# A change to a kernel

A Trainium2 kernel in raw Bass. Each change is traced through the code before it is run; then its result is given, and at the end why.

## The inputs

From the reference program:

~~~python
D_MODEL = 2048
BATCH = 1
SEQ = 256
DEPTH = 2
CHUNK = 64
N_MIXERS = 2
N_A = (DEPTH + 1) // 2
N_B = DEPTH // 2
RMS_EPS = 1e-6
A_HEAD = 64
A_HEADS = D_MODEL // A_HEAD
A_DECAY_LORA = max(32, int(round(1.8 * D_MODEL ** 0.5 / 32)) * 32)
A_AAA_LORA = max(32, int(round(1.8 * D_MODEL ** 0.5 / 32)) * 32)
A_MV_LORA = max(32, int(round(1.3 * D_MODEL ** 0.5 / 32)) * 32)
A_GATE_LORA = max(32, int(round(0.6 * D_MODEL ** 0.8 / 32)) * 32)
A_GN_EPS = A_HEAD * 1e-5
B_HEADS = 16
B_HEAD_DIM = 128
B_KV_RANK = 512
B_IDX_HEADS = 8
B_IDX_DIM = 128
TOPK_MAX = 256
Q_BLOCK = 128
B_Q_W = B_HEADS * B_HEAD_DIM
B_QI_W = B_IDX_HEADS * B_IDX_DIM
B_IN_W = B_Q_W + B_KV_RANK + B_QI_W + B_IDX_DIM + B_IDX_HEADS
B_SCALE = B_HEAD_DIM ** -0.5
B_IDX_W_SCALE = (B_IDX_HEADS ** -0.5) * (B_IDX_DIM ** -0.5)
D_FF = ((8 * D_MODEL // 3 + 255) // 256) * 256
kernel_name = 'hybrid_rwkv7_dsa_adaln_encoder'
~~~

The reference program's inputs, by name, type and shape:

~~~text
x: float32 [1, 256, 2048]
c: float32 [1, 2048]
ada_w: float32 [2, 2048, 12288]
ada_b: float32 [2, 12288]
a_mu: float32 [1, 6, 2048]
a_w_rkv: float32 [1, 3, 2048, 2048]
a_w0: float32 [1, 2048]
a_w1: float32 [1, 2048, 96]
a_w2: float32 [1, 96, 2048]
a_a0: float32 [1, 2048]
a_a1: float32 [1, 2048, 96]
a_a2: float32 [1, 96, 2048]
a_v0: float32 [0, 2048]
a_v1: float32 [0, 2048, 64]
a_v2: float32 [0, 64, 2048]
a_g1: float32 [1, 2048, 256]
a_g2: float32 [1, 256, 2048]
a_k_k: float32 [1, 2048]
a_k_a: float32 [1, 2048]
a_r_k: float32 [1, 32, 64]
a_ln_w: float32 [1, 2048]
a_ln_b: float32 [1, 2048]
a_w_o: float32 [1, 2048, 2048]
b_w_in: float32 [1, 2048, 3720]
b_kv_norm: float32 [1, 512]
b_kidx_norm: float32 [1, 128]
b_w_uk: float32 [1, 16, 128, 512]
b_w_uv: float32 [1, 16, 512, 128]
b_w_o: float32 [1, 2048, 2048]
f_w1: float32 [2, 2048, 5632]
f_w3: float32 [2, 2048, 5632]
f_w2: float32 [2, 5632, 2048]
final_norm: float32 [2048]
~~~

## The kernel

This version passes the check below. Parts that the changes do not touch are left out, as marked.

~~~python
from contextlib import ExitStack
import concourse.bass as bass
from concourse import mybir
P = 128
T = 256
D = 2048
KT = D // P
FF = 5632
FT = FF // P
HD = 64
C = 64
NC = T // C
COLS = 256
UK = 4
UNIT = UK * COLS
RAW, SPL = 8, 4
EARLY = 8
# ... lines 18 to 25 left out
ATT_SCALE = 128 ** -0.5
# ... lines 27 to 45 left out
class Evac:
    has_pool = False
    def __init__(self, prog):
        self.p = prog
        self.c0 = prog.cgs
        self.small = prog.small
    def dve_start(self, dve):
        pass
    def act(self, act, i, g, used):
        self.small_out(act, i, g, used)
    def small_out(self, act, i, g, used):
        p = self.p
        act.wait_ge(p.s("unit_used"), i * 8 + used)
        act.wait_ge(p.s(f"group_taken{g}"), i + (self.c0 + 1))
        p.nc.scalar.activation(self.small[:, g], p.ps[:, 2 * g:2 * g + 2, T:2 * T], ACT.Copy).then_inc(p.s(f"small_out{g}"), 1)
    def halves_added(self, dve, i, g, out):
        p = self.p
        dve.wait_ge(p.s(f"small_out{g}"), i + (self.c0 + 1))
        p.nc.vector.tensor_tensor(out, p.ps[:, 2 * g:2 * g + 2, 0:T], self.small[:, g], ADD).then_inc(p.s(f"group_taken{g}"), 1)
class Normed:
# ... lines 66 to 71 stand in the diff
    def pe_head(self, pe):
        self.p.sum_squares(pe, self.n0)
# ... lines 74 to 79 stand in the diff
        if k >= 4:
            dve.wait_ge(p.s("act_ready"), self.a0 + k - 3)
        at = 16 * self.scale + k
        p.nc.vector.scalar_tensor_tensor(p.nt[:, k % 4, :], p.x[:, k, :], p.mod[:, at:at + 1], p.rstd[:], MUL,
                                         MUL).then_inc(p.s("normed"), 1)
    def high(self, act, k):
        p = self.p
        act.wait_ge(p.s("normed"), self.t0 + k + 1)
        at = 16 * self.shift + k
        p.nc.scalar.activation(p.act_hi[:, k, :], p.nt[:, k % 4, :], ACT.Identity, bias=p.mod[:, at:at + 1]).then_inc(p.s("act_hi"), 1)
    def low(self, dve, k):
        p = self.p
        dve.wait_ge(p.s("act_hi"), self.a0 + k + 1)
        at = 16 * self.shift + k
        p.nc.vector.scalar_tensor_tensor(p.act_lo[:, k, :], p.nt[:, k % 4, :], p.mod[:, at:at + 1],
                                         p.act_hi[:, k, :].bitcast(F32), ADD, SUB).then_inc(p.s("act_ready"), 1)
class Mixed:
    def __init__(self, prog, mu, dst):
        self.p, self.mu, self.hi, self.lo = prog, mu, dst[:, :, 0, :], dst[:, :, 1, :]
        self.m0, self.a0 = prog.mixes, KT * prog.acts
        prog.mixes += KT
        prog.acts += 1
    def pe_head(self, pe):
        pass
    def act_head(self, act):
        self.m1(act, 0, 0)
    def dve_head(self, dve):
        pass
    def m1(self, act, k, c):
# ... lines 109 to 111 left out
        p.nc.scalar.activation(p.m1[:, c % 2:c % 2 + 1, :], p.hpad[:, bass.ds(k, 1), 1:T + 1], ACT.Copy,
                               scale=p.omu[:, bass.ds(k + 16 * self.mu, 1)]).then_inc(p.s("mix_m1"), 1)
    def mix(self, dve, k, c, out):
        p = self.p
        dve.wait_ge(p.s("mix_m1"), k + (self.m0 + 1))
        p.nc.vector.scalar_tensor_tensor(out, p.hpad[:, bass.ds(k, 1), 0:T], p.pv[:, bass.ds(k + (PV_MU + 16 * self.mu), 1)],
                                         p.m1[:, c % 2:c % 2 + 1, :], MUL, ADD).then_inc(p.s("mixed"), 1)
    def copy(self, act, k, c):
        p = self.p
        act.wait_ge(p.s("mixed"), k + (self.m0 + 1))
        p.nc.scalar.activation(self.hi[:, bass.ds(k, 1), :], p.mixf[:, c:c + 1, :], ACT.Copy).then_inc(p.s("act_hi"), 1)
    def first(self, dve, k):
        if k >= 4:
            dve.wait_ge(self.p.s("act_ready"), self.a0 + k - 3)
        self.mix(dve, k, k, self.p.mixf[:, k % 4:k % 4 + 1, :])
    def high(self, act, k):
        if k < KT - 1:
            self.m1(act, k + 1, k + 1)
        self.copy(act, k, k % 4)
    def low(self, dve, k, c=None):
        p = self.p
        c = k % 4 if c is None else c
# ... lines 134 to 139 stand in the diff
        for b in range(2):
            self.copy(act, i * 4 + (2 * g + b), 2 * g + b)
    def beside_dve(self, dve, i, g):
        for b in range(2):
            k = i * 4 + (2 * g + b)
            dve.wait_ge(self.p.s("act_ready"), k + (self.a0 - 3))
            self.mix(dve, k, b, self.p.mixf[:, 2 * g + b:2 * g + b + 1, :])
        for b in range(2):
            self.low(dve, i * 4 + (2 * g + b), 2 * g + b)
class MixedWhole:
    def __init__(self, prog, inputs):
        self.p, self.inputs, self.m0 = prog, inputs, prog.mixes
        prog.mixes += KT * len(inputs)
    def act_one(self, act, mu, k, step, c):
        p = self.p
        act.wait_ge(p.s("mixed"), step + (self.m0 - 1))
        p.nc.scalar.activation(p.m1[:, c % 2:c % 2 + 1, :], p.hpad[:, bass.ds(k, 1), 1:T + 1], ACT.Copy,
                               scale=p.omu[:, bass.ds(k + 16 * mu, 1)]).then_inc(p.s("mix_m1"), 1)
# ... lines 158 to 165 left out
        for q, (mu, tiles) in enumerate(self.inputs):
            for b in range(2):
                yield mu, tiles, i * 4 + (2 * g + b), i * (4 * n) + (2 * g * n + 2 * q + b), b
    def beside_act(self, act, i, g):
        for mu, tiles, k, step, c in self.steps(i, g):
            self.act_one(act, mu, k, step, c)
    def beside_dve(self, dve, i, g):
        for mu, tiles, k, step, c in self.steps(i, g):
            self.dve_one(dve, mu, tiles, k, step, c)
class ToScratch(Evac):
    has_pool = True
    def __init__(self, prog, quantity, n):
        super().__init__(prog)
        self.q, self.n = quantity, n
    def dve(self, dve, i, g, used):
        p = self.p
        if not (isinstance(i, int) and i + self.c0 == 0):
            dve.wait_ge(p.s(f"stored{g}"), i * 16 + 16 * self.c0)
        self.halves_added(dve, i, g, p.stg[g][:])
    def pool(self, pool):
        p = self.p
        with pool.Fori(0, self.n) as i:
            for g in range(2):
                pool.wait_ge(p.s(f"group_taken{g}"), i + (self.c0 + 2))
                pool.dma_start(p.scr[self.q, bass.ds(i * 4 + 2 * g, 2)].rearrange("m p t -> p m t"),
                               p.stg[g][:]).then_inc(p.s(f"stored{g}"), 16)
class AddGated(Evac):
    def __init__(self, prog, gate, squares=False):
        super().__init__(prog)
        self.gate, self.squares = gate, squares
        self.g0 = prog.gateds
        prog.gateds += 8
        if squares:
            self.q0 = prog.squares
            prog.squares += 8
    def dve_start(self, dve):
# ... lines 202 to 207 stand in the diff
            return
        p = self.p
        act.wait_ge(p.s("x_added"), i * 2 + (self.g0 + g + 1))
        act.wait_ge(p.s("square_added"), i * 2 + (self.q0 + g))
        p.nc.scalar.activation(p.tmp[:], p.x[:, bass.ds(i * 4 + 2 * g, 2), :], ACT.Square).then_inc(p.s("squared"), 1)
    def dve(self, dve, i, g, used):
        p = self.p
        self.halves_added(dve, i, g, p.gsum[:, g])
        dve.wait_ge(p.s(f"group_taken{g}"), i + (self.c0 + 2))
# ... lines 217 to 220 left out
        last.then_inc(p.s("x_added"), 1)
# ... lines 222 to 225 left out
class Glu(Evac):
    def __init__(self, prog, n):
        super().__init__(prog)
        self.c = prog.glus
        prog.glus += n
    def act(self, act, i, g, used):
        p, nc, s = self.p, self.p.nc, self.p.s
        self.small_out(act, i, g, used)
        if g == 0:
            act.wait_ge(s("group_taken0"), i + (self.c0 + 2))
            act.wait_ge(s("hidden"), i + (self.c + 1))
            nc.scalar.activation(p.sig[:], p.sgt[:], ACT.Sigmoid).then_inc(s("sigmoid"), 1)
        else:
            act.wait_ge(s("hidden"), i + (self.c + 2))
            nc.scalar.activation(p.hid_hi[:, bass.ds(i * 2, 2), :], p.hf[:], ACT.Copy).then_inc(s("hid_hi"), 1)
    def dve(self, dve, i, g, used):
# ... lines 242 to 245 left out
        else:
            dve.wait_ge(s("sigmoid"), i + (self.c + 1))
            nc.vector.tensor_tensor(p.sgt[:], p.sgt[:], p.sig[:], MUL).then_inc(s("silu"), 1)
            dve.wait_ge(s("hid_lo"), i + (self.c + 1))
            self.halves_added(dve, i, 1, p.hf[:])
            dve.wait_ge(s("silu"), i + (self.c + 1))
            dve.wait_ge(s("group_taken1"), i + (self.c0 + 2))
            nc.vector.tensor_tensor(p.hf[:], p.sgt[:], p.hf[:], MUL).then_inc(s("hidden"), 1)
            dve.wait_ge(s("hidden"), i + (self.c + 2))
# ... lines 255 to 260 stand in the diff
        self.small = prog.small_beside_proj
# ... lines 262 to 267 stand in the diff
        self.sems = {}
        self.split_units = 0
        self.pairs = 0
        self.cgs = 0
        self.natives = 0
        self.norms = 0
        self.normed = 0
        self.split_ahead = False
# ... lines 276 to 278 left out
        self.gateds = 0
        self.mixes = 0
        self.spills = 0
# ... lines 282 to 287 stand in the diff
            self.sems[name] = self.nc.alloc_semaphore(name)
        return self.sems[name]
    def arm(self, eng, names):
        for name in names:
            eng.sem_inc(self.s(name), 1)
    def layout(self):
        nc = self.nc
        at = [16512]
        def place(name, shape, dt=F32, offset=None):
            size = 4
# ... lines 298 to 312 left out
        self.ada_ring, _ = place("ada_ring", [P, 2, D])
        self.ada_acc, o_acc = place("ada_acc", [P, D])
        self.hid, o_hid = place("hid", [P, KT, 2, T], F32R)
        self.hid_hi, self.hid_lo = self.hid[:, :, 0, :], self.hid[:, :, 1, :]
# ... lines 317 to 328 left out
        self.sc, _ = place("sc", [P, KT])
# ... lines 330 to 360 left out
        def rw(name, shape):
            size = 4
# ... lines 363 to 404 left out
    def unit_sources(self, w, kt=UK):
        view = w.rearrange("(k p) n -> p k n", p=P)
        def source(i, u):
            g, q = u // 4, u % 4
            return view[:, q * kt:(q + 1) * kt, bass.ds(i * (2 * COLS) + g * COLS, COLS)], (kt, COLS)
        return source
    def load_unit(self, sp, u, src):
        ap, shape = src
        n = 1
        for z in shape:
            n *= z
        dst = self.raw[:ap.shape[0], u, 0:n]
        if len(shape) == 2:
            dst = dst.rearrange("p (a b) -> p a b", a=shape[0])
        sp.dma_start(dst, ap).then_inc(self.s(f"unit_loaded{u}"), 16)
# ... lines 420 to 424 left out
    def split_hi(self, act, i, u, s0, p0, n):
        act.wait_ge(self.s(f"unit_loaded{u}"), i * 16 + 16 * (p0 + 1))
        v = s0 + u - SPL + 1
        if not (isinstance(i, int) and i * 8 + v <= 0):
            act.wait_ge(self.s("unit_used"), i * 8 + v)
        self.nc.scalar.activation(self.whi[:, u % SPL, 0:n], self.raw[:, u, 0:n], ACT.Copy).then_inc(self.s("hi_ready"), 1)
    def split_lo(self, dve, i, u, s0, n):
        dve.wait_ge(self.s("hi_ready"), i * 8 + (s0 + u + 1))
        self.nc.vector.tensor_tensor(self.wlo[:, u % SPL, 0:n], self.raw[:, u, 0:n],
                                     self.whi[:, u % SPL, 0:n].bitcast(F32), SUB).then_inc(self.s("unit_split"), 1)
    def multiply(self, u, kt, k0, ktotal, cols, blocks, src, banks):
        last = None
        hi = self.whi[:, u % SPL, 0:kt * cols].rearrange("p (k n) -> p k n", k=kt)
        lo = self.wlo[:, u % SPL, 0:kt * cols].rearrange("p (k n) -> p k n", k=kt)
        for b, (c0, c1) in enumerate(blocks):
            o = self.ps[0:c1 - c0, banks[b], :]
            for kk in range(kt):
                k = k0 + kk
                self.nc.tensor.matmul(o, hi[:, kk, c0:c1], src[:, k].rearrange("p a t -> p (a t)"), start=k == 0, stop=False)
                last = self.nc.tensor.matmul(o[:, T:2 * T], lo[:, kk, c0:c1], src[:, k, 0, :], start=False, stop=k == ktotal - 1)
        return last
    def ada_load(self, sp, src, slot):
        dst = self.ada_ring[:, slot]
        if len(src.shape) == 3:
            dst = dst.rearrange("p (k n) -> p k n", k=src.shape[1])
        sp.dma_start(dst, src).then_inc(self.s(f"ada_loaded{slot}"), 16)
# ... lines 451 to 484 stand in the diff
        for n, name in enumerate(("a_w0", "a_a0", "a_k_k", "a_k_a", "a_r_k", "a_ln_w", "a_ln_b", "final_norm")):
            a = I[name]
            if name == "a_r_k":
                a = a[0].rearrange("(k h) c -> k (h c)", h=2)
            elif name == "final_norm":
# ... lines 490 to 492 left out
            rows.append((1, (16 * n, 16 * n + 16), a))
        for layer in range(2):
# ... lines 495 to 499 left out
        with nc.Block() as block:
# ... lines 501 to 579 left out
            def _(dve):
# ... lines 581 to 604 left out
                for piece in range(2):
                    for k in range(KT):
                        a = 16 * piece + k
                        dve.wait_ge(s(f"first_loaded{a % 6}"), 16 * (a // 6 + 1))
                        if k == 0:
                            if piece:
                                dve.wait_ge(s("ada_summed"), piece)
                            nc.vector.tensor_scalar(self.ada_acc[:], self.first_ring[a % 6], self.sc[:, 0:1], None, MUL).then_inc(s("ada_added"), 1)
                        else:
                            dve.wait_ge(s("ada_added"), a)
                            nc.vector.scalar_tensor_tensor(self.ada_acc[:], self.first_ring[a % 6], self.sc[:, k:k + 1],
                                                           self.ada_acc[:], MUL, ADD).then_inc(s("ada_added"), 1)
                        if a == 4:
                            nc.vector.memset(self.hpad[:, :, 0:1], 0.0)
# ... lines 619 to 625 stand in the diff
                pe.wait_ge(s("rows_loaded"), 16 * len(rows))
                for n, (t, r, at) in enumerate(tables):
                    last = nc.tensor.transpose(ps[:, 4 + n // 4, (n % 4) * P:(n % 4) * P + r], self.prow[0:r, t, :],
# ... lines 629 to 638 left out
                    last.then_inc(s("x_turned"), 1)
                pe.wait_ge(s("square_added"), 8)
                for b in range(2):
# ... lines 642 to 648 stand in the diff
            last = self.nc.tensor.matmul(self.ps[:, 6, 0:T], self.ones[:], self.sqacc[:, b, :], start=b == 0, stop=b == 1)
        last.then_inc(self.s("sum_square"), 1)
    def rstd_from_sums(self, act, n0):
        nc, s = self.nc, self.s
        act.wait_ge(s("sum_square"), n0 + 1)
        nc.scalar.activation(self.rstd[:], self.ps[:, 6, 0:T], ACT.Ln, scale=1.0 / D, bias=self.cst[:, 0:1]).then_inc(s("ln_ms"), 1)
        act.wait_ge(s("ln_ms"), n0 + 1)
        nc.scalar.activation(self.rstd[:], self.rstd[:], ACT.Exp, scale=-0.5).then_inc(s("rstd"), 1)
    def modulate_first(self):
        nc = self.nc
        scale = lambda k: self.mod[:, 16 + k:17 + k]
        shift = lambda k: self.mod[:, k:k + 1]
        with nc.Block(no_gpsimd_drain=True) as block:
            @block.scalar
            def _(act):
                for k in range(0, KT, 2):
                    nc.scalar.activation(self.hpad[:, k, 1:T + 1], self.hpad[:, k, 1:T + 1], ACT.Identity, scale=scale(k), bias=shift(k))
            @block.vector
# ... lines 667 to 822 stand in the diff
        self.pairs += 2
        self.natives += 16
        self.cgs_stored = c0 + 12
# ... lines 826 to 831 left out
        mixed = MixedWhole(self, [(4, self.lmix[1])])
        with nc.Block() as block:
# ... lines 834 to 872 left out
            def _(pe):
# ... lines 874 to 889 left out
                for n, (q, t) in enumerate(groups):
                    if t == 0:
                        pe.wait_ge(s("lora_hid"), q + 1)
                    per = 4 if q < 2 else 2
# ... lines 894 to 913 left out
    def rwkv(self):
# ... lines 915 to 929 left out
        sums0 = self.ada_sums
# ... lines 931 to 961 left out
        with nc.Block() as block:
            @block.sync
            def _(sp):
                view = self.i["ada_w"][0].rearrange("(p k) n -> p k n", k=KT)
                def ada(i, u):
# ... lines 967 to 969 left out
                def tiles(i):
# ... lines 971 to 978 left out
                def body(i, more):
# ... lines 980 to 1003 left out
            def _(act):
# ... lines 1005 to 1058 left out
                def evac(i, name, dst, b):
# ... lines 1060 to 1087 left out
                def stage_C(i, post, prep):
                    for c in range(NC):
# ... lines 1090 to 1094 left out
                        if c < NC - 1:
                            for j in range(2):
                                act.wait_ge(s("Sp"), i * 6 + (2 * c + j + 1))
                                nc.scalar.activation(R[j]["S"][:], bank(j, 1, slice(c * HD, (c + 1) * HD)), ACT.Copy,
                                                     scale=R[j]["Pi_end"][:, c:c + 1]).then_inc(s("S"), 1)
# ... lines 1100 to 1125 left out
            def _(dve):
# ... lines 1127 to 1218 left out
                def adas(i, *ns):
                    for n in ns:
                        ada_op(dve, i, n)
# ... lines 1222 to 1296 left out
                dve.sem_inc(s("ada_added"), L * LOADS)
# ... lines 1298 to 1303 left out
            def _(pe):
# ... lines 1305 to 1328 left out
                def pairs(j, q, b, lhsT):
# ... lines 1330 to 1476 left out
    def ffn(self, layer, pieces, following):
        I = self.i
        w1, w3 = (I[n][layer].rearrange("(k p) n -> p k n", p=P) for n in ("f_w1", "f_w3"))
        w2 = I["f_w2"][layer]
        runs = ((0, 16), (16, 16), (32, 12))
        phases = []
        for t0, nt in runs:
            def up(i, u, t0=t0):
                q = u % 4
# ... lines 1486 to 1499 stand in the diff
            q = u % 4
            return (w1 if u < 4 else w3)[:, q * UK:(q + 1) * UK, bass.ds(i * COLS, COLS)], (UK, COLS)
        return dict(source=up, size=UNIT)
    def index_key(self, following):
        nc, s, ps = self.nc, self.s, self.ps
        s0, p0 = self.split_units, self.pairs
        self.split_units += 8
        self.pairs += 1
        n = 2 * 136
        with nc.Block() as block:
            @block.sync
            def _(sp):
                for u in range(RAW):
                    sp.wait_ge(s("unit_split"), s0 + u + 1)
# ... lines 1514 to 1617 left out
    def heads(self):
        nc, s, ps, A = self.nc, self.s, self.ps, self.A
        parts = (slice(0, P), slice(P, P + T))
        with nc.Block() as block:
# ... lines 1622 to 1630 left out
            def _(act):
                with act.Fori(0, HEADS // 2) as i:
# ... lines 1633 to 1643 left out
                    for j in range(2):
# ... lines 1645 to 1647 left out
                        for qt in range(2):
                            last = nc.scalar.activation(b["lgf"][:, parts[qt]], b["lgf"][:, parts[qt]], ACT.Exp, bias=b["st"][:, 2 + qt:3 + qt],
                                                        scale=ATT_SCALE, accum_out=b["st"][:, 4 + qt:5 + qt])
# ... lines 1651 to 1737 left out
        with nc.Block(no_gpsimd_drain=True) as block:
# ... lines 1739 to 1778 left out
    def build(self):
        I = self.i
        rkv = [dict(source=self.unit_sources(I["a_w_rkv"][0, q]), size=UNIT) for q in range(3)]
        w1, a1, g1 = (I[n][0].rearrange("(k p) n -> p k n", p=P) for n in ("a_w1", "a_a1", "a_g1"))
        def lora_inner(i, u):
# ... lines 1784 to 1786 left out
        w_o = dict(source=self.unit_sources(I["a_w_o"][0]))
        self.prologue(rkv[0])
        if self.stop == 0:
            return
        local = [n for n in self.sems if n in PROLOGUE_ONLY or n.startswith("first_loaded")]
        self.nc.clear_and_free_semaphores([self.sems.pop(n) for n in local])
# ... lines 1793 to 1802 stand in the diff
        self.s("sums_zeroed")
        self.s("x_added")
        kept = set(self.sems) | {"ada_loaded0", "ada_loaded1", "sums_zeroed", "x_added"}
        self.rwkv()
        local = [n for n in self.sems if n not in kept]
        self.nc.clear_and_free_semaphores([self.sems.pop(n) for n in local])
# ... lines 1809 to 1836 stand in the diff
INPUTS = ["x", "c", "ada_w", "ada_b", "a_mu", "a_w_rkv", "a_w0", "a_w1", "a_w2", "a_a0", "a_a1", "a_a2", "a_g1", "a_g2",
          "a_k_k", "a_k_a", "a_r_k", "a_ln_w", "a_ln_b", "a_w_o", "b_w_in", "b_kv_norm", "b_kidx_norm", "b_w_uk",
          "b_w_uv", "b_w_o", "f_w1", "f_w3", "f_w2", "final_norm"]
# ... lines 1840 to 1859 left out
~~~

## The check

Each version is built for the chip and then run in the instruction-level simulator with its race detector on. The run must end, and the outputs must be finite and agree with the reference within bounds. A version can fail by a data race, a semaphore race, a deadlock, NaN or inf, wrong values, a read of memory that it has not written, or a refusal by the build. The simulator fills memory that was never written with NaN and refuses most reads of bytes that still belong to an earlier tile.

## Change 1, to the kernel above

~~~diff
--- before.py
+++ after.py
@@ -66,6 +66,7 @@
     def __init__(self, prog, shift, scale):
         self.p, self.shift, self.scale = prog, shift, scale
         self.n0, self.t0, self.a0 = prog.norms, prog.normed, KT * prog.acts
+        self.x0 = prog.gateds
         prog.norms += 1
         prog.normed += KT
         prog.acts += 1
@@ -74,6 +75,9 @@
     def act_head(self, act):
         self.p.rstd_from_sums(act, self.n0)
     def dve_head(self, dve):
+        for piece in (self.shift, self.scale):
+            self.p.mod_wait(dve, piece)
+        dve.wait_ge(self.p.s("x_added"), self.x0)
         dve.wait_ge(self.p.s("rstd"), self.n0 + 1)
     def first(self, dve, k):
         p = self.p
@@ -134,6 +138,8 @@
         dve.wait_ge(p.s("act_hi"), k + (self.a0 + 1))
         p.nc.vector.tensor_tensor(self.lo[:, bass.ds(k, 1), :], p.mixf[:, c:c + 1, :], self.hi[:, bass.ds(k, 1), :].bitcast(F32),
                                   SUB).then_inc(p.s("act_ready"), 1)
+    def pe_wait(self, pe, tiles):
+        pe.wait_ge(self.p.s("act_ready"), self.a0 + tiles)
     def beside_act(self, act, i, g):
         for b in range(2):
             self.m1(act, i * 4 + (2 * g + b), b)
@@ -202,6 +208,7 @@
         if self.squares:
             self.p.nc.vector.memset(self.p.sqacc[:], 0.0).then_inc(self.p.s("sums_zeroed"), 1)
             dve.wait_ge(self.p.s("sums_zeroed"), self.q0 // 8)
+        self.p.mod_wait(dve, self.gate)
     def act(self, act, i, g, used):
         self.small_out(act, i, g, used)
         if not self.squares:
@@ -255,6 +262,8 @@
             dve.wait_ge(s("hid_hi"), i + (self.c + 1))
             nc.vector.tensor_tensor(p.hid_lo[:, bass.ds(i * 2, 2), :], p.hf[:], p.hid_hi[:, bass.ds(i * 2, 2), :].bitcast(F32),
                                     SUB).then_inc(s("hid_lo"), 1)
+    def pe_wait(self, pe, tiles):
+        pe.wait_ge(self.p.s("hid_lo"), self.c + 1 + (tiles + 1) // 2)
 class ToProj(Evac):
     def __init__(self, prog):
         super().__init__(prog)
@@ -262,6 +271,178 @@
     def dve(self, dve, i, g, used):
         p = self.p
         self.halves_added(dve, i, g, p.proj[:, bass.ds(i * 4 + 2 * g, 2), :])
+class Linear:
+    def __init__(self, prog, phase, n, following, act_src, prepare=None, evac=None, ada=(), kt=UK, first_loaded=RAW, beside=(),
+                 ready=None):
+        p = self.p = prog
+        self.phase, self.n, self.following, self.act_src, self.prepare, self.evac = phase, n, following, act_src, prepare, evac
+        self.kt, self.first_loaded, self.beside, self.ready = kt, first_loaded, beside, ready
+        self.has_pool, self.size = evac.has_pool, kt * COLS
+        self.s0, self.p0, self.c0 = p.split_units, p.pairs, p.cgs
+        p.split_units += 8 * n
+        p.pairs += n
+        p.cgs += n
+        self.split_before, p.split_ahead = p.split_ahead, bool(following and "size" in following)
+        self.ahead = following["size"] if p.split_ahead else None
+        self.stretches, self.sums, at = [], {}, 0
+        if p.rows_done is not None:
+            self.sums[0], p.rows_done = p.take_piece(p.rows_done), None
+        for lo, hi, a in ada:
+            assert a % 2 == 0 and a // 16 == (a + 2 * (hi - lo) - 1) // 16
+            if lo > at:
+                self.stretches.append((at, lo, None))
+            self.stretches.append((lo, hi, a))
+            at = hi
+            if (a + 2 * (hi - lo)) % 16 == 0:
+                if hi == n:
+                    p.rows_done = a // 16
+                else:
+                    self.sums[hi] = p.take_piece(a // 16)
+        if at < n:
+            self.stretches.append((at, n, None))
+    def over(self, eng, lo, hi, body):
+        if hi - lo == 1:
+            body(lo)
+        elif hi > lo:
+            with eng.Fori(lo, hi) as i:
+                body(i)
+    def sync(self, sp):
+        p, s, n = self.p, self.p.s, self.n
+        for u in range(self.first_loaded, RAW):
+            p.load_unit(sp, u, self.phase["source"](0, u))
+        def raw_pair(i, source, a, r):
+            for u in range(RAW):
+                if source is not None:
+                    sp.wait_ge(s("unit_split"), i * 8 + (self.s0 + u + 1))
+                    p.load_unit(sp, u, source(i, u))
+                if a is not None and u % 4 == 1:
+                    p.ada_stream(sp, a, r, u // 4)
+        for lo, hi, a in self.stretches:
+            self.over(sp, lo, min(hi, n - 1), lambda i: raw_pair(i, lambda i, u: self.phase["source"](i + 1, u), a, i - lo))
+        lo, hi, a = self.stretches[-1]
+        raw_pair(n - 1, (lambda i, u: self.following["source"](0, u)) if self.following else None, a, n - 1 - lo)
+    def scalar(self, act):
+        p, s0, p0, size, n = self.p, self.s0, self.p0, self.size, self.n
+        prepare, evac = self.prepare, self.evac
+        for u in range(4):
+            if prepare and u:
+                for k in range(4 * u - 2, 4 * u):
+                    prepare.high(act, k)
+            if u == 3 or not self.split_before:
+                p.split_hi(act, 0, u, s0, p0, size)
+            if prepare:
+                if u == 0:
+                    prepare.act_head(act)
+                for k in range(4 * u, 4 * u + 2):
+                    prepare.high(act, k)
+        if prepare:
+            for k in range(KT - 2, KT):
+                prepare.high(act, k)
+        def half(i):
+            for u in range(4, 8):
+                p.split_hi(act, i, u, s0, p0, size)
+            evac.act(act, i, 0, s0 + 4)
+            for m in self.beside:
+                m.beside_act(act, i, 0)
+        def body(i):
+            half(i)
+            for u in range(4):
+                p.split_hi(act, i + 1, u, s0, p0, size)
+            evac.act(act, i, 1, s0 + 8)
+            for m in self.beside:
+                m.beside_act(act, i, 1)
+        if s0 == 0:
+            body(0)
+        self.over(act, 0 if s0 else 1, n - 1, body)
+        half(n - 1)
+        if self.ahead:
+            for u in range(3):
+                p.split_hi(act, n, u, s0, p0, self.ahead)
+        evac.act(act, n - 1, 1, s0 + 8)
+        for m in self.beside:
+            m.beside_act(act, n - 1, 1)
+    def vector(self, dve):
+        p, s0, size, n = self.p, self.s0, self.size, self.n
+        prepare, evac = self.prepare, self.evac
+        evac.dve_start(dve)
+        for u in range(4):
+            if u == 3 or not self.split_before:
+                p.split_lo(dve, 0, u, s0, size)
+            if prepare:
+                if u == 0:
+                    prepare.dve_head(dve)
+                else:
+                    for k in range(4 * u - 2, 4 * u):
+                        prepare.low(dve, k)
+                for k in range(4 * u, 4 * u + 4):
+                    prepare.first(dve, k)
+                    if k >= 4 * u + 2:
+                        prepare.low(dve, k - 2)
+        if prepare:
+            for k in range(KT - 2, KT):
+                prepare.low(dve, k)
+        for lo, hi, a in self.stretches:
+            def body(i, tail=False, piece=None):
+                for u in range(4, 7):
+                    p.split_lo(dve, i, u, s0, size)
+                if piece is not None:
+                    p.ada_finish(dve, *piece)
+                if a is not None:
+                    if a % 16 == 0 and i is lo:
+                        p.ada_zero(dve)
+                    p.ada_add(dve, a, i - lo, 0)
+                p.split_lo(dve, i, 7, s0, size)
+                evac.dve(dve, i, 0, s0 + 4)
+                for m in self.beside:
+                    m.beside_dve(dve, i, 0)
+                for u in range(4):
+                    if a is not None and u == 3:
+                        p.ada_add(dve, a, i - lo, 1)
+                    if not tail:
+                        p.split_lo(dve, i + 1, u, s0, size)
+                    elif self.ahead and u < 3:
+                        p.split_lo(dve, n, u, s0, self.ahead)
+                evac.dve(dve, i, 1, s0 + 8)
+                for m in self.beside:
+                    m.beside_dve(dve, i, 1)
+            first = lo
+            if lo in self.sums or (a is not None and a % 16 == 0):
+                body(lo, lo == n - 1, self.sums.get(lo))
+                first = lo + 1
+            self.over(dve, first, min(hi, n - 1), lambda i: body(i))
+            if hi == n and first < n:
+                body(n - 1, True)
+    def tensor(self, pe):
+        p, s, n, kt = self.p, self.p.s, self.n, self.kt
+        prepare, ready = self.prepare, self.ready
+        if prepare:
+            prepare.pe_head(pe)
+        def body(i, piece=None, starts=False):
+            for g in range(2):
+                pe.wait_ge(s(f"group_taken{g}"), i + (self.c0 + 1))
+                for q in range(4):
+                    u = 4 * g + q
+                    pe.wait_ge(s("unit_split"), i * 8 + (self.s0 + u + 1))
+                    if prepare and g == 0:
+                        pe.wait_ge(s("act_ready"), prepare.a0 + kt * (q + 1))
+                    if ready and g == 0 and starts:
+                        ready.pe_wait(pe, kt * (q + 1))
+                    p.multiply(u, kt, kt * q, 4 * kt, COLS, ((0, P), (P, 2 * P)), self.act_src,
+                               (2 * g, 2 * g + 1)).then_inc(s("unit_used"), 1)
+                if g == 0 and piece is not None:
+                    p.ada_sum(pe, *piece)
+        at = 0
+        if ready or 0 in self.sums:
+            body(0, self.sums.get(0), True)
+            at = 1
+        for b in sorted(self.sums):
+            if b:
+                self.over(pe, at, b, body)
+                body(b, self.sums[b])
+                at = b + 1
+        self.over(pe, at, n, body)
+    def pool(self, pool):
+        self.evac.pool(pool)
 class Program:
     def __init__(self, nc, ctx, ins, out):
         self.nc, self.ctx, self.i, self.out = nc, ctx, ins, out
@@ -282,6 +463,8 @@
         self.acts = 0
         self.ada_zeros = 0
         self.ada_sums = 0
+        self.rows_done = None
+        self.mods = {}
         self.layout()
     def s(self, name):
         if name not in self.sems:
@@ -451,34 +634,38 @@
     def ada_rows(self, a, step=0):
         layer, q = divmod(a // 16, 6)
         return self.i["ada_w"][layer].rearrange("(p k) n -> p k n", k=KT)[:, bass.ds(step + a % 16, 1), q * D:(q + 1) * D].rearrange("p k n -> p (k n)")
-    def ada_stream(self, sp, a, per, r, j):
-        sp.wait_ge(self.s("ada_added"), r * per + (a + j - 1))
-        self.ada_load(sp, self.ada_rows(a, r * per + j), j % 2)
+    def ada_stream(self, sp, a, r, j):
+        sp.wait_ge(self.s("ada_added"), r * 2 + (a + j - 1))
+        self.ada_load(sp, self.ada_rows(a, r * 2 + j), j % 2)
     def ada_zero(self, dve):
-        if self.ada_sums:
-            dve.wait_ge(self.s("ada_summed"), self.ada_sums)
         self.ada_zeros += 1
         self.nc.vector.memset(self.ada_acc[:], 0.0).then_inc(self.s("ada_zeroed"), 1)
         dve.wait_ge(self.s("ada_zeroed"), self.ada_zeros)
-    def ada_add(self, dve, a, per, r, j):
-        dve.wait_ge(self.s(f"ada_loaded{j % 2}"), r * (8 * per) + 16 * ((a - 32 + j) // 2 + 1))
-        dve.wait_ge(self.s("ada_added"), r * per + (a + j))
-        self.nc.vector.scalar_tensor_tensor(self.ada_acc[:], self.ada_ring[:, j % 2, :], self.sc[:, bass.ds(r * per + (a % 16 + j), 1)],
+    def ada_add(self, dve, a, r, j):
+        dve.wait_ge(self.s(f"ada_loaded{j % 2}"), r * 16 + 16 * ((a - 32 + j) // 2 + 1))
+        dve.wait_ge(self.s("ada_added"), r * 2 + (a + j))
+        self.nc.vector.scalar_tensor_tensor(self.ada_acc[:], self.ada_ring[:, j % 2, :], self.sc[:, bass.ds(r * 2 + (a % 16 + j), 1)],
                                             self.ada_acc[:], MUL, ADD).then_inc(self.s("ada_added"), 1)
-    def ada_sum(self, pe, piece, sums):
+    def take_piece(self, piece):
+        self.ada_sums += 1
+        return piece, self.ada_sums
+    def ada_sum(self, pe, piece, n):
         pe.wait_ge(self.s("ada_added"), 16 * (piece + 1))
-        if sums:
-            pe.wait_ge(self.s("mod_ready"), sums)
+        if n > 1:
+            pe.wait_ge(self.s("mod_ready"), n - 1)
         for m in range(KT):
             last = self.nc.tensor.matmul(self.ps[:, 7, m:m + 1], self.ada_acc[:, m * P:(m + 1) * P], self.ones[:, 0:1],
                                          start=True, stop=True)
         last.then_inc(self.s("ada_summed"), 1)
-    def ada_finish(self, dve, piece):
-        self.ada_sums += 1
-        dve.wait_ge(self.s("ada_summed"), self.ada_sums)
+    def ada_finish(self, dve, piece, n):
+        dve.wait_ge(self.s("ada_summed"), n)
         sl = slice(16 * piece, 16 * piece + 16)
         bias = self.pv[:, PV_ADA + 16 * piece:PV_ADA + 16 * piece + 16]
         self.nc.vector.tensor_tensor(self.mod[:, sl], self.ps[:, 7, 0:16], bias, ADD).then_inc(self.s("mod_ready"), 1)
+        self.mods[piece] = n
+    def mod_wait(self, eng, piece):
+        if piece in self.mods:
+            eng.wait_ge(self.s("mod_ready"), self.mods[piece])
     def prologue(self, first):
         nc, s, ps, I = self.nc, self.s, self.ps, self.i
         rows = [(0, 96, I["a_mu"][0].rearrange("m (k c) -> (m k) c", c=P))]
@@ -619,7 +806,7 @@
                             dve.wait_ge(s("rstd"), 1)
                             for m in range(KT):
                                 nc.vector.tensor_tensor(self.hpad[:, m, 1:T + 1], self.x[:, m, :], self.rstd[:], MUL)
-                    self.ada_finish(dve, piece)
+                    self.ada_finish(dve, piece, piece + 1)
             @block.tensor
             def _(pe):
                 pe.wait_ge(s("ident"), 1)
@@ -642,7 +829,7 @@
                     last = nc.tensor.matmul(ps[:, 6, 0:T], self.ones[:], self.sqfirst[:, b, :], start=b == 0, stop=b == 1)
                 last.then_inc(s("sum_square"), 1)
                 for piece in range(2):
-                    self.ada_sum(pe, piece, piece)
+                    self.ada_sum(pe, *self.take_piece(piece))
     def sum_squares(self, pe, n0):
         pe.wait_ge(self.s("square_added"), self.squares_at[n0])
         for b in range(2):
@@ -667,156 +854,30 @@
             def _(dve):
                 for k in range(1, KT, 2):
                     nc.vector.tensor_scalar(self.hpad[:, k, 1:T + 1], self.hpad[:, k, 1:T + 1], scale(k), shift(k), MUL, ADD)
-    def linear(self, name, phase, n, following, act_src, prepare=None, evac=None, ada=(), kt=UK,
-               first_loaded=RAW, beside=()):
-        nc, s = self.nc, self.s
-        s0, p0, c0 = self.split_units, self.pairs, self.cgs
-        self.split_units += 8 * n
-        self.pairs += n
-        self.cgs += n
-        size = kt * COLS
-        runs, at = [], 0
-        for lo, hi, a, per in ada:
-            assert a % 2 == 0 and a // 16 == (a + per * (hi - lo) - 1) // 16
-            if lo > at:
-                runs.append((at, lo, None, 0))
-            runs.append((lo, hi, a, per))
-            at = hi
-        if at < n:
-            runs.append((at, n, None, 0))
-        sums0 = self.ada_sums
-        split_before, self.split_ahead = self.split_ahead, bool(following and "size" in following)
-        ahead = following["size"] if self.split_ahead else None
-        def over(eng, lo, hi, body):
-            if hi - lo == 1:
-                body(lo)
-            elif hi > lo:
-                with eng.Fori(lo, hi) as i:
-                    body(i)
-        with nc.Block(no_gpsimd_drain=not evac.has_pool) as block:
+    def together(self, *phases):
+        with self.nc.Block(no_gpsimd_drain=not any(p.has_pool for p in phases)) as block:
             @block.sync
             def _(sp):
-                for u in range(first_loaded, RAW):
-                    self.load_unit(sp, u, phase["source"](0, u))
-                def raw_pair(i, source, a, per, r):
-                    for u in range(RAW):
-                        if source is not None:
-                            sp.wait_ge(s("unit_split"), i * 8 + (s0 + u + 1))
-                            self.load_unit(sp, u, source(i, u))
-                        if a is not None and u % (8 // per) == 1:
-                            self.ada_stream(sp, a, per, r, u // (8 // per))
-                for lo, hi, a, per in runs:
-                    over(sp, lo, min(hi, n - 1), lambda i: raw_pair(i, lambda i, u: phase["source"](i + 1, u), a, per, i - lo))
-                raw_pair(n - 1, (lambda i, u: following["source"](0, u)) if following else None, runs[-1][2], runs[-1][3], n - 1 - runs[-1][0])
+                for p in phases:
+                    p.sync(sp)
             @block.scalar
             def _(act):
-                for u in range(4):
-                    if prepare and u:
-                        for k in range(4 * u - 2, 4 * u):
-                            prepare.high(act, k)
-                    if u == 3 or not split_before:
-                        self.split_hi(act, 0, u, s0, p0, size)
-                    if prepare:
-                        if u == 0:
-                            prepare.act_head(act)
-                        for k in range(4 * u, 4 * u + 2):
-                            prepare.high(act, k)
-                if prepare:
-                    for k in range(KT - 2, KT):
-                        prepare.high(act, k)
-                def half(i):
-                    for u in range(4, 8):
-                        self.split_hi(act, i, u, s0, p0, size)
-                    evac.act(act, i, 0, s0 + 4)
-                    for m in beside:
-                        m.beside_act(act, i, 0)
-                def body(i):
-                    half(i)
-                    for u in range(4):
-                        self.split_hi(act, i + 1, u, s0, p0, size)
-                    evac.act(act, i, 1, s0 + 8)
-                    for m in beside:
-                        m.beside_act(act, i, 1)
-                if s0 == 0:
-                    body(0)
-                over(act, 0 if s0 else 1, n - 1, body)
-                half(n - 1)
-                if ahead:
-                    for u in range(3):
-                        self.split_hi(act, n, u, s0, p0, ahead)
-                evac.act(act, n - 1, 1, s0 + 8)
-                for m in beside:
-                    m.beside_act(act, n - 1, 1)
+                for p in phases:
+                    p.scalar(act)
             @block.vector
             def _(dve):
-                evac.dve_start(dve)
-                for u in range(4):
-                    if u == 3 or not split_before:
-                        self.split_lo(dve, 0, u, s0, size)
-                    if prepare:
-                        if u == 0:
-                            prepare.dve_head(dve)
-                        else:
-                            for k in range(4 * u - 2, 4 * u):
-                                prepare.low(dve, k)
-                        for k in range(4 * u, 4 * u + 4):
-                            prepare.first(dve, k)
-                            if k >= 4 * u + 2:
-                                prepare.low(dve, k - 2)
-                if prepare:
-                    for k in range(KT - 2, KT):
-                        prepare.low(dve, k)
-                for lo, hi, a, per in runs:
-                    if a is not None and a % 16 == 0:
-                        self.ada_zero(dve)
-                    def body(i, tail=False):
-                        def adas(u):
-                            if a is not None and (u + 1) % (8 // per) == 0:
-                                self.ada_add(dve, a, per, i - lo, (u + 1) // (8 // per) - 1)
-                        for u in range(4, 8):
-                            adas(u - 4)
-                            self.split_lo(dve, i, u, s0, size)
-                        evac.dve(dve, i, 0, s0 + 4)
-                        for m in beside:
-                            m.beside_dve(dve, i, 0)
-                        for u in range(4):
-                            adas(u + 4)
-                            if not tail:
-                                self.split_lo(dve, i + 1, u, s0, size)
-                            elif ahead and u < 3:
-                                self.split_lo(dve, n, u, s0, ahead)
-                        evac.dve(dve, i, 1, s0 + 8)
-                        for m in beside:
-                            m.beside_dve(dve, i, 1)
-                    over(dve, lo, min(hi, n - 1), body)
-                    if hi == n:
-                        body(n - 1, True)
-                    if a is not None and (a + per * (hi - lo)) % 16 == 0:
-                        self.ada_finish(dve, a // 16)
+                for p in phases:
+                    p.vector(dve)
             @block.tensor
             def _(pe):
-                if prepare:
-                    prepare.pe_head(pe)
-                sums = sums0
-                for lo, hi, a, per in runs:
-                    def body(i):
-                        for g in range(2):
-                            pe.wait_ge(s(f"group_taken{g}"), i + (c0 + 1))
-                            for q in range(4):
-                                u = 4 * g + q
-                                pe.wait_ge(s("unit_split"), i * 8 + (s0 + u + 1))
-                                if prepare and g == 0:
-                                    pe.wait_ge(s("act_ready"), prepare.a0 + kt * (q + 1))
-                                self.multiply(u, kt, kt * q, 4 * kt, COLS, ((0, P), (P, 2 * P)), act_src,
-                                              (2 * g, 2 * g + 1)).then_inc(s("unit_used"), 1)
-                    over(pe, lo, hi, body)
-                    if a is not None and (a + per * (hi - lo)) % 16 == 0:
-                        self.ada_sum(pe, a // 16, sums)
-                        sums += 1
-            if evac.has_pool:
+                for p in phases:
+                    p.tensor(pe)
+            if any(p.has_pool for p in phases):
                 @block.gpsimd
                 def _(pool):
-                    evac.pool(pool)
+                    for p in phases:
+                        if p.has_pool:
+                            p.pool(pool)
     def loras(self, following):
         nc, s, ps, I = self.nc, self.s, self.ps, self.i
         p0, n0, m0, c0 = self.pairs, self.natives, self.mixes, self.cgs
@@ -1486,14 +1547,17 @@
                 return (w1 if u < 4 else w3)[:, q * UK:(q + 1) * UK, bass.ds(i * COLS + t0 * P, COLS)], (UK, COLS)
             phases.append((dict(source=up, size=UNIT), nt // 2, UK))
             phases.append((dict(source=self.unit_sources(w2[t0 * P:(t0 + nt) * P], nt // 4), size=nt // 4 * COLS), 4, nt // 4))
+        linears, up = [], None
         for n, (phase, pairs, kt) in enumerate(phases):
             after = phases[n + 1][0] if n + 1 < len(phases) else following
             if n % 2 == 0:
                 prepare = None if n else Normed(self, 6 * layer + 3, 6 * layer + 4)
-                self.linear("up", phase, pairs, after, self.act, prepare, Glu(self, pairs), pieces[n])
+                up = Glu(self, pairs)
+                linears.append(Linear(self, phase, pairs, after, self.act, prepare, up, pieces[n]))
             else:
-                self.linear("down", phase, pairs, after, self.hid, None, AddGated(self, 6 * layer + 5, n == 5),
-                            pieces[n], kt)
+                linears.append(Linear(self, phase, pairs, after, self.hid, None, AddGated(self, 6 * layer + 5, n == 5),
+                                      pieces[n], kt, ready=up))
+        return linears
     def ffn_first(self, layer):
         w1, w3 = (self.i[n][layer].rearrange("(k p) n -> p k n", p=P) for n in ("f_w1", "f_w3"))
         def up(i, u):
@@ -1793,10 +1857,13 @@
         self.modulate_first()
         halves = (self.act, self.hid, self.act)
         mixed = Mixed(self, 0, halves[0])
+        phases, before = [], None
         for q in range(3):
             after = Mixed(self, (2, 3)[q], halves[q + 1]) if q < 2 else MixedWhole(self, [(1, self.lmix[0]), (5, self.lmix[2])])
-            self.linear("rkv"[q], rkv[q], 4, rkv[q + 1] if q < 2 else dict(source=lora_inner), halves[q], mixed if q == 0 else None,
-                        ToScratch(self, q, 4), ada=((), [(0, 4, 32, 2)], [(0, 4, 40, 2)])[q], beside=(after,))
+            phases.append(Linear(self, rkv[q], 4, rkv[q + 1] if q < 2 else dict(source=lora_inner), halves[q], None if q else mixed,
+                                 ToScratch(self, q, 4), ([(2, 4, 32)], [(0, 4, 36)], [(0, 2, 44)])[q], beside=(after,), ready=before))
+            before = after
+        self.together(*phases)
         self.loras(w_o)
         if self.stop == 1:
             return
@@ -1809,28 +1876,24 @@
         if self.stop == 2:
             return
         hid = self.hid
-        self.linear("w_o", w_o, 4, self.ffn_first(0), hid, None, AddGated(self, 2, True), [(0, 4, 80, 2)], first_loaded=EARLY)
-        if self.stop == 3:
-            return
         w_in = I["b_w_in"][0]
         dsa_in = dict(source=self.unit_sources(w_in[:, 0:3584]), size=UNIT)
         tail_view = w_in.rearrange("(k p) n -> p k n", p=P)
         dsa_tail = dict(source=lambda i, u: (tail_view[:, 2 * u:2 * u + 2, 3584:3720], (2, 136)))
         b_w_o = dict(source=self.unit_sources(I["b_w_o"][0]))
-        self.ffn(0, [[(0, 4, 88, 2), (4, 8, 96, 2)], [(0, 4, 104, 2)], [(0, 8, 112, 2)], [(0, 4, 128, 2)],
-                     [(0, 4, 136, 2), (4, 6, 144, 2)], [(0, 4, 148, 2)]], dsa_in)
-        if self.stop == 4:
-            return
-        self.linear("dsa", dsa_in, 7, dsa_tail, self.act, Normed(self, 6, 7), ToProj(self), [(0, 2, 156, 2), (2, 6, 160, 2)])
+        phases = [Linear(self, w_o, 4, self.ffn_first(0), hid, None, AddGated(self, 2, True), [(0, 4, 80)], first_loaded=EARLY)]
+        phases += self.ffn(0, [[(0, 4, 88), (4, 8, 96)], [(0, 4, 104)], [(0, 8, 112)], [(0, 4, 128)],
+                               [(0, 4, 136), (4, 6, 144)], [(0, 4, 148)]], dsa_in)
+        phases.append(Linear(self, dsa_in, 7, dsa_tail, self.act, Normed(self, 6, 7), ToProj(self), [(0, 2, 156), (2, 7, 160)]))
+        self.together(*phases)
         self.index_key(b_w_o)
         if self.stop == 5:
             return
         self.index()
         self.heads()
-        self.linear("b_w_o", b_w_o, 4, self.ffn_first(1), hid, None, AddGated(self, 8, True), [(0, 4, 168, 2)])
-        if self.stop == 6:
-            return
-        self.ffn(1, [[(0, 8, 176, 2)]] + [()] * 5, None)
+        phases = [Linear(self, b_w_o, 4, self.ffn_first(1), hid, None, AddGated(self, 8, True), [(0, 3, 170)])]
+        phases += self.ffn(1, [[(0, 8, 176)]] + [()] * 5, None)
+        self.together(*phases)
         if self.stop == 7:
             return
         self.final()
~~~

### Trace

1. Hunks in order.
- `Normed`: new `x0 = prog.gateds`. `dve_head` adds waits on `mod_ready` and `x_added`.
- `Mixed.pe_wait` waits `act_ready`; `Glu.pe_wait` waits `hid_lo`; `AddGated.dve_start` gains `mod_wait`.
- `linear` becomes class `Linear`. Counters are taken at construction and engine bodies emitted later. ADA column sums (PSUM bank 7, `ada_acc`) move into the middle of a body.
- `Program`: `rows_done`, `mods`. ADA helpers lose `per` (fixed at 2), and `ada_zero` loses its `ada_summed` wait.
- Prologue calls take the new signatures.
- `together` puts several phases in one Block.
- `ffn` returns a list; `build` has new ADA ranges and three merged Blocks.

2. ADA rows, traced by range. rkv gives 32..35 (trips 2,3), 36..43, 44..47 (trips 0,1). 44+4=48 with hi=2≠4, so `sums[2]` holds piece 2. w_o gives 80..87. up0 gives 88..95, then 96..103, with `sums[4]` for piece 5. down0 gives 104..111 with hi==n, so `rows_done=6` and up1 gets `sums[0]`. up1 gives 112..127, and piece 7 goes to down1. down1 gives 128..135. up2 (n=6) gives 136..143 and 144..147, with piece 8 at 4. down2 gives 148..155. dsa gives 156..159 (piece 9 at 2) and 160..169. b_w_o gives 170..175 (piece 10 at 3). Layer 1 up0 gives 176..191, piece 11 at its down0. No gap, and each assert holds (44..47 is one piece, 170..175 is one piece).

3. Are stretch edges emitted once? q0 vector: stretch (0,2,None) is a Fori; lo=2 has a%16==0, so body(2) with the zero, then first=3, an empty `over(3,3)` and body(3,True). b_w_o: stretch (3,4,None) has 3 in sums, so body(3, True, piece), first=4, and `first < n` stops a duplicate. dsa: body(2), Fori 3..5, body(6,True) with r=4, rows 168 and 169. `i is lo` is true only in the explicit first body. On PE, q2: body(0), body(1), body(2,piece), body(3). Closed.

4. Ring counts. Row 36: `16 * ((a - 32 + j) // 2 + 1)` = 48, the third load of slot 0 (32, 34, 36). Row 32 loads after `ada_added` ≥ 31, and the prologue ends at 32. Row 96 loads at ≥ 95, when row 94 has left slot 0. SP issues j=0 at u=1 and j=1 at u=5. DVE adds j=0 after split 6 and j=1 before the next trip's split 3; SP needs only splits 0..5 of this trip for j=1. No cycle.

5. Can `ada_zero` without its wait overwrite `ada_acc` while PE reads it? `ada_finish` is emitted before the zero in the same body at 96, 112, 128, 144 and 160, and begins with `dve.wait_ge(self.s("ada_summed"), n)`. Row 32 follows the prologue's finish. Row 176 follows piece 10's finish in b_w_o. Row 80 follows the rwkv Block, whose ADA lines are left out. On printed lines this is closed.

6. Does the mid-body sum deadlock? DVE in body(b) does splits 4..6 and waits `ada_summed`. PE needs units 0..3 of trip b (split in the previous half), `group_taken0` from trip b-1, and `ada_added` = 16*(piece+1), whose last add was in trip b-1, or in the previous phase's tail where `u == 3` still adds. All precede the wait. Bank 7 is rewritten only after `mod_ready` ≥ n-1, so DVE's read never meets PE's write; phases use banks 0..3 and bank 6.

7. Numbers from `take_piece`: prologue 1, 2; piece 2 gets 3, at construction and before `rwkv()` runs. Later lists are built after rwkv, in emission order. Whether rwkv calls a changed helper with the old signature stands in omitted lines, so it is not guessed at.

8. Activation buffers without Block boundaries. q1's beside work writes `act`, which q0's matmuls read. `beside_act` follows `evac.act`, which waits `unit_used` ≥ s0+4 of q1; matmuls complete in program order, so q0 is finished. DVE's `low` waits `act_hi` after that. q2's writes are held the same way. RAW: `pe.wait_ge(self.p.s("act_ready"), self.a0 + tiles)` reaches a0+16 in trip 0, and `before` is the mixer writing that phase's source.

9. `hid`: `hid_lo` starts at 1, as `i + (self.c + 1)` shows at i=0, so pair j done means c+2+j. For kt=3, tiles 3, 6, 9, 12 need pairs 2, 3, 5, 6; the formula gives c+3, c+4, c+6, c+7. Exact. The next up phase writes `hid_hi` after `unit_used` s0+8 of its own units, so the preceding down's reads are over.

10. `mixf`: slot 2g+b equals k%4, and `k + (self.a0 - 3)` covers the tile four earlier, across mixers too. `stg`: q1 trip 0 waits `stored` ≥ 64, the four stores of q0. The mixer counts m0 = 0, 16, 32, 48 stay continuous.

11. Normed phases in one Block. `x0` is 8 for up0 and 32 for dsa, matching 8 `x_added` increments per AddGated. `rstd` depends on `sum_square`, which depends on all squares and on PE having left the preceding phase. So DVE's writes of `nt` and Act's of `act_hi` follow every old reader. The down2 memset of `sqacc` follows PE's earlier read, since DVE waited for `rstd` in up0. `proj` and `small_beside_proj` may share bytes with FFN buffers. Their first dsa writes follow `unit_used` s0+4, which needs all 16 `act_ready` and hence DVE beyond down2.

12. FFN scratch: could `gsum` or `tmp` overlay `sgt`, `sig` or `hf`? DVE leaves up only after `hid_hi`, Act's last read of `hf`; `Square` waits `x_added`. Ordered either way.

13. `mod` read after write on DVE. The Trainium skill (VectorE page) warns that a `[P,1]` operand written just before on the same engine is read stale. Pieces 2, 5, 6, 7, 8, 9, 10 are in `mods` before their `mod_wait`. Piece 11 is not: layer 1's down0 calls `dve_start` before body(0) emits `ada_finish(11)`, so `mod_wait` emits nothing there. Is gate 11 then read unordered? After the finish come `split_lo` 7, `halves_added`, and `dve.wait_ge(p.s(f"group_taken{g}"), i + (self.c0 + 2))`, which waits for a DVE instruction issued after the finish. The queue is strict FIFO with the pipe drained between instructions, and that page says one intervening DVE op removes the staleness. The kernel's `last.then_inc` over two DVE ops leans on the same completion order. Closed, though by a thinner line than the rest.

14. Phase joins on splitting: the tail splits units 0..2 ahead, and the next phase splits u=3 since `split_before` is set at construction. s0, p0 and c0 are chained. SP loads the next phase through `following`, with `first_loaded` 8 adding none. The final `following` is None and a is None there. The pool body runs only in the rkv Block, three Fori loops with c0 = 0, 4, 8. All consistent.

15. No printed line shows a fault. The riskiest new access is gate piece 11's read in layer 1's down0, closed by the `group_taken` wait. Next is the overwrite of `act` in q1, closed by `unit_used` ≥ s0+4. What remains open is rwkv's hidden ADA code. The forecast is a pass.

Verdict before the run: it passes the check (chance of passing: 77 in 100).

### Result

The version failed with a semaphore race.

~~~text
SemaphoreRace: DVE (I-11057) increments semaphore 143:normed from 0 to 1 but is not ordered after Pool (I-8653), which cleared it: on hardware the increment may land before that and be discarded.
~~~

## Trying a fix

The message says that DVE's I-11057 takes semaphore 143, `normed`, from 0 to 1 with no order after Pool's I-8653, which cleared it. `normed` is first used by the `Normed` of up0. The printed clear before that is the one after `rwkv()`; 143 is likely a freed rwkv number handed out again. `sums_zeroed` and `x_added` escape because they are allocated earlier and kept. Before the change, w_o had its own Block, whose end stood between clear and up0. `together(*phases)` now puts both in one Block, and no wait there leads back to Pool. A repair can put Pool's clear before every engine's new increments. A Block boundary directly after it also covers `sigmoid`, `silu` and `hid_hi`, and takes no more semaphores. The prologue's clear already has `modulate_first`'s Block after it.

~~~diff
--- before.py
+++ after.py
@@ -1874,4 +1874,5 @@
         local = [n for n in self.sems if n not in kept]
         self.nc.clear_and_free_semaphores([self.sems.pop(n) for n in local])
+        self.together()
         if self.stop == 2:
             return
~~~

`together()` without phases opens and closes a Block of the same kind that w_o had, with no Pool body. Its end should again order Pool's clear before DVE's first `normed`, while w_o, the FFN and dsa stay merged. No count or buffer changes. The risks are that a Block with empty bodies builds no barrier, and that a later phase join or layer 1's gate piece 11 hides a second fault. A pass is likelier. Chance of passing: 77 in 100.

The patched version passed the check.

The run confirms that a Block end between clear and w_o supplies the missing order; it was not run on a chip. That cures the fault, though every engine now meets there, so w_o starts only after the clear. The merged Block stays. Naming `normed` and every other semaphore first named inside the merged Block beside `self.s("sums_zeroed")`, before `kept` is taken, would be another repair; the full list rests partly on left-out lines. The pass fits the clear after `rwkv()` as the one in the message; which rwkv semaphore held number 143 stands in left-out lines.

## Why change 1 failed

The rule comes from the message: an increment must be ordered after the clear of its semaphore, or hardware may discard it. The Trainium skill's overview says that engines synchronise only through semaphores, so a place earlier in the program gives no order between two engines. Before the change the end of w_o's Block stood between. In the merged Block DVE still does its w_o work before its first `normed`, but no printed wait in that work leads back to Pool; whether a chip would in fact lose an increment was not run.

The trace in hindsight. No step visited semaphore lifetime. Step 1 reduced `together` to "puts several phases in one Block", and step 14 checked counters, loads, splitting and the Pool body at the joins, but no semaphore's allocation. The removed per-phase `with nc.Block(...)` was taken as protecting buffers alone. So "All consistent" in step 14 was false for the join of w_o and up0, and step 15, which left only rwkv's hidden ADA code open, missed this join and forecast a pass wrongly.

The printed code held the clue: `self.s("sums_zeroed")` and `self.s("x_added")` are named before `self.rwkv()` and kept, and w_o, the first phase after the clear, uses both. The same question put to the phases newly joined to that Block leads to `Normed.first` and `Glu`. Step 11 followed `rstd` and `sum_square` in detail but never asked when `normed` gets its id.

Step 13's "with the pipe drained between instructions" says too much: the VectorE page lets an instruction that is not held start earlier, and says the DRAIN does not make a same-engine read safe. The closure itself holds, by the intervening DVE ops and the `group_taken` wait. The patched version leaves that read unchanged. The recounted rows, `x0` values and `hid_lo` thresholds hold.

To carry over. When a change removes a Block end that follows a `clear_and_free_semaphores`, list every semaphore first named between the clear and the next point where all engines meet. Check that its number cannot be one of those cleared, as when it is allocated before the clear and kept, or that its increments and the waits on it are ordered after the clear.
